# A change to a kernel

A Trainium2 kernel in raw Bass. Each change is traced through the code before it is run; then its result is given, and at the end why.

## The inputs

From the reference program:

~~~python
D_MODEL = 1024
BATCH = 1
SEQ = 256
DEPTH = 2
CHUNK = 64
D_FF = 4096
LN_EPS = 1e-5
NORM_EPS = 1e-6
H_A = 4
DK_A = 128
DV_A = 128
CONV_K = 4
A_QK = H_A * DK_A
A_V = H_A * DV_A
H_B = 4
D_B = 128
B_PREV = 8
REL_CLIP = 128
B_W = H_B * D_B
H_C = 8
HKV_C = 2
G_C = H_C // HKV_C
D_C = 64
WINDOW = 128
C_PREV = WINDOW // CHUNK
C_Q = H_C * D_C
C_KV = HKV_C * D_C
N_BRANCH = 3
IN_SPLITS = (A_QK, A_QK, A_V, H_A, H_A, A_V, B_W, B_W, B_W, C_Q, C_KV, C_KV)
D_IN = sum(IN_SPLITS)
N_EVEN = (DEPTH + 1) // 2
N_ODD = DEPTH // 2
EPS = 1e-6
ROPE_THETA = 10000.0
D_FF_2 = -(-(8 * D_MODEL) // (3 * 256)) * 256
CONV_WIDTH = D_MODEL // 2
POOL_WIDTH = D_MODEL - CONV_WIDTH
POOL_WINDOWS = (2, 4, 8, 16)
POOL_GROUP = POOL_WIDTH // len(POOL_WINDOWS)
SHORT_CONV_K = 3
EVEN_IN = 3 * CONV_WIDTH + POOL_WIDTH
HEAD_DIM = 64
NSA_WIDTH = D_MODEL // 2
NSA_HEADS = NSA_WIDTH // HEAD_DIM
NSA_KV_GROUPS = 2
GROUP_SIZE = NSA_HEADS // NSA_KV_GROUPS
KV_WIDTH = NSA_KV_GROUPS * HEAD_DIM
def setup_inputs(seed=0):
    out = dict(first_inputs(seed))
    for name, value in second_inputs(seed + 1).items():
        if name != "x":
            out[name + "_2"] = value
    return out
def setup_inputs(seed=0):
    import zlib
    import numpy as np
    out = dict(_drawn_inputs(seed))
    spreads = {}
    factors = {'b_in': 8.0,
     'a_log': 3.249,
     'gdn_norm_g': 8.0,
     'rel_bias': 8.0,
     'sinks': 8.0,
     'b_gate': 8.0,
     'q_norm_2': 8.0,
     'k_norm_2': 8.0,
     'cmp_pos_2': 6.027,
     'conf_dw_b_2': 7.311,
     'conf_ln_g_2': 4.925,
     'conf_ln_b_2': 8.0}
    for name, (base, spread) in spreads.items():
        noise = np.random.default_rng([zlib.crc32(name.encode()), seed]).standard_normal(out[name].shape)
        drawn = base * np.exp(spread * noise) if base else spread * noise
        out[name] = jnp.asarray(drawn.astype(out[name].dtype))
    for name, factor in factors.items():
        out[name] = (out[name] * factor).astype(out[name].dtype)
    return out
~~~

## The kernel

This version passes the check below. Parts that the changes do not touch are left out, as marked.

~~~python
from contextlib import ExitStack
import numpy as np
import concourse.bass as bass
from concourse import mybir
ALU = mybir.AluOpType
ACT = mybir.ActivationFunctionType
AX = mybir.AxisListType.X
F = mybir.dt.float32
R = mybir.dt.float32r
P = 128
T = 256
SKIP = False
# ... lines 13 to 59 left out
    for at, table in ((C_CM1, seen.astype(np.float32)), (C_CMB, np.where(seen, 0.0, NEG)),
                      (C_COS, np.cos(ang)), (C_SIN, np.sin(ang))):
# ... lines 62 to 86 left out
    def put(self, eng, fn, args, kw, tokens, sig=True):
# ... lines 88 to 107 left out
def build(nc, a, out, stop=None):
    with ExitStack() as ctx:
# ... lines 110 to 115 left out
        CO = sb("CO", [P, NCONST])
# ... lines 117 to 125 left out
        ST = sb("ST", [P, 64])
        PS = ctx.enter_context(nc.psum_tensor("PS", [P, 8, 512], F))
# ... lines 128 to 133 left out
        def at(off, name, shape, dt=F):
            n = 4
            for s in shape[1:]:
                n *= s
            assert off + n <= room, (name, off + n, room)
            if name not in made:
                tile = nc.alloc_sbuf_tensor_at(name, shape, dt, offset=base + off)
                made[name] = tile[tuple(slice(None) for _ in shape)]
            return made[name]
# ... lines 143 to 147 left out
        def trace(units):
            q = Queues(sems, {"sp": nc.sync.dma_start, "pool": nc.gpsimd.dma_start, "act": nc.scalar.dma_start})
            V, S, G, E = nc.vector, nc.scalar, nc.gpsimd, nc.tensor
            def pe(fn, *args, w=None, sig=False, **kw):
                return q.put("pe", fn, args, kw, w, sig=sig)
            def act(fn, *args, w=None, **kw):
                return q.put("act", fn, args, kw, w)
            def dve(fn, *args, w=None, **kw):
                return q.put("dve", fn, args, kw, w)
            def pool(fn, *args, w=None, **kw):
                return q.put("pool", fn, args, kw, w)
            cm = {n: CO[:, k * P:(k + 1) * P] for k, n in enumerate(CMAT)}
            ident = cm["ident"]
# ... lines 161 to 202 left out
            def bank():
                return free_banks.pop(0)
            def drop(b, *tok):
                free_banks.append((b, list(tok)))
# ... lines 207 to 238 left out
            def run(gen):
                for _ in gen:
                    pass
# ... lines 242 to 263 left out
            vec = {}
            vn = 0
            vec_tok = []
# ... lines 267 to 377 left out
            def out_rows(w, nk, xh, xl, xt, scale, ln, order=None):
                sts = {0: [], 1: []}
                for half in range(2):
                    bks = [bank(), bank()]
                    yield from rows(w, nk, half * 512, [(0, 512, bks)], xh, xl, xt, order)
                    for t in range(2):
                        tok = residual(half, t, bks[t][0], scale, done[t])
                        sts[t].append(stats(half, t, tok) if ln else tok)
                        if half == 1 and ln:
                            ln_finish(t, sts[t])
                            turn(t)
                if ln:
                    gbt[0] = s["xh"][1]
                else:
                    for t in range(2):
                        s["x"][t] = sts[t][1]
                        s["xh"][t] = sts[t]
                        turn(t)
# ... lines 396 to 466 left out
            def softmax_rows(sv, nh, pv, k, scale, w, sink=None):
# ... lines 468 to 479 left out
                for h in range(nh):
                    t4 = act(S.activation, pv[:, h, :], sv[:, h, :], ACT.Exp, bias=n_[:, h:h + 1], scale=scale,
# ... lines 482 to 488 left out
            def block_attention(l, q_ap, k_ap, v_ap, qk_tok, v_tok, group, k, toh, tol, res, kind, extra):
# ... lines 490 to 521 left out
                for n, h in enumerate(hs):
                    for kt in range(t + 1):
                        i = len(idx)
                        idx[h, kt] = i
                        tok = pe(E.transpose, tv[:, i, :], pv[:, n, kt * P:kt * P + P], ident,
# ... lines 527 to 530 left out
                yield
# ... lines 532 to 549 left out
                yield
            def split_out(b, r, m, nt, t0, t, toh, tol, tok):
# ... lines 552 to 554 left out
                t2 = dve(V.tensor_tensor, lo, src, hi.bitcast(F), ALU.subtract, w=[t1, tok])
                drop(b, t1, t2)
                return [t1, t2]
            def pipeline(gens, fill, each):
                live = []
                gens = list(gens)
                while gens or live:
                    new = [gens.pop(0)] if gens else []
                    keep = []
                    for n, g in enumerate(new + live):
                        if n == len(new + live) - 1:
                            fill(each)
                        try:
                            next(g)
                            keep.append(g)
                        except StopIteration:
                            pass
                    live = [g for g in keep if g not in new] + new
            def dump(OH, w):
                hh = OH[stop[1]]
                for t in range(2):
                    s["x"][t] = pool(G.tensor_tensor, X[:, t, 0:512].rearrange("p (h n) -> p h n", h=4),
# ... lines 577 to 582 left out
            def mixer1(l):
                K = 1024
# ... lines 585 to 605 left out
                r2 = pool(G.tensor_copy, RBX[:, 0:64], bcast(RBX[:, 64:65], 4, 64), w=r1)
                r3 = pool(G.tensor_copy, RBX[:, 256:384], bcast(RBX[:, 255:256], 4, 128), w=r1)
# ... lines 608 to 612 left out
                pz = pool(G.memset, QP[:, :, 0:3], 0.0)
                w_in = a["w_in"][l]
                qk = []
                for part, c0 in enumerate((2056, 2568)):
                    bks = [bank() for _ in range(4)]
                    run(cols(w_in, c0, 4, bks, xtok))
                    key = ("qb", "kb")[part]
                    for j in range(4):
                        qk.append(dve(V.tensor_scalar, QK[:, 4 * part + j, :], PS[:, bks[j][0], 0:T],
                                      vec[key, l][:, j:j + 1], 128.0 ** -0.5 if part == 0 else 1.0,
                                      ALU.add, ALU.mult, w=[done["c", j], vec_tok]))
                        drop(bks[j][0], qk[-1])
                bks = [bank(), bank()]
                run(rows(w_in, 8, 3080, [(0, 512, bks)], XTH, XTL, xtok))
# ... lines 627 to 631 left out
                bks = [bank() for _ in range(4)]
                run(cols(w_in, 3592, 4, bks, xtok))
                qc = []
                for j in range(4):
                    qc.append(dve(V.tensor_scalar, QC[:, j, :], PS[:, bks[j][0], 0:T], vec["qc", l][:, j:j + 1],
                                  None, ALU.add, w=[done["c", j], vec_tok]))
# ... lines 638 to 651 left out
                k1_ = dve(V.tensor_scalar, KC[:, 0, :], PS[:, kb_[0], 0:T], vec["kc", l], None, ALU.add,
                          w=[tk, vec_tok])
# ... lines 654 to 660 left out
                pe(E.matmul, PS[0:64, b_, 0:T], ident[:, 64:128], KC[:, 0, :], start=True, stop=True, w=[k1_, bw, co])
                tk = pe(E.matmul, PS[64:128, b_, 0:T], ident[:, 0:64], KC[:, 0, :], start=True, stop=True, sig=True)
# ... lines 663 to 668 left out
                W_ = {n: at(2048 * k, f"g{n}", [P, 4, P]) for k, n in enumerate(TL)}
# ... lines 670 to 675 left out
                def decays():
                    zt = [ready["z", 0], ready["z", 1]]
                    tb = act(S.activation, s2["BE"], BA[:, :, 0:4], ACT.Exp, scale=-1.0, w=zt)
# ... lines 679 to 681 left out
                    t1 = dve(V.tensor_tensor, s2["T1"], BA[:, :, 4:8], heads(smv["dt_bias", l], 2), ALU.add, w=[zt, sm_tok])
# ... lines 683 to 695 left out
                    t4 = dve(V.tensor_scalar, sc["T1"], sc["T1"], 0.0, None, ALU.max, w=t3)
                    t4 = dve(V.scalar_tensor_tensor, out=sc["T1"], in0=sc["T2"], scalar=2.0, in1=sc["T1"],
                             op0=ALU.mult, op1=ALU.add, w=t4)
                    tg_ = dve(V.scalar_tensor_tensor, out=s2["GG"], in0=s2["T1"], scalar=-1.0, in1=heads(EA, 2),
                              op0=ALU.mult, op1=ALU.mult, w=[t4, te])
                    ready["g"], ready["beta"] = tg_, tb
                def z_gate():
                    for t in range(2):
                        z1 = act(S.activation, Z[:, t, :], Z[:, t, :], ACT.Silu, w=ready["z", t])
                        ready["z", t] = pool(G.tensor_tensor, Z[:, t, :].rearrange("p (h n) -> p h n", h=4),
# ... lines 706 to 708 left out
                def conv_silu(j):
                    cw = [vec["conv", l, k][:, j:j + 1] for k in range(4)]
                    tc = dve(V.tensor_scalar, QX[:, j, :], QP[:, j, 3:259], cw[3], None, ALU.mult,
                             w=[ready["q", j], pz, vec_tok])
# ... lines 713 to 721 left out
                def square(pr):
                    src = QX[:, 2 * pr:2 * pr + 2, :].rearrange("p a b -> p (a b)")
                    nb["sq", pr] = act(S.activation, (SS, VN)[pr % 2], src, ACT.Square,
                                       w=[qx[pr // 2], nb.get(("mm", pr - 2))])
# ... lines 726 to 735 left out
                def roots():
                    b, _ = nb["b"]
                    t1 = act(S.activation, NR, PS[:, b, 0:16], ACT.Sqrt, bias=epsc[1e-6], w=[nb["mm", 3], epst])
                    drop(b, t1)
                    nb["rn"] = dve(V.reciprocal, NR, NR, w=t1)
                def turned():
                    b, bw = bank()
                    t1 = pe(E.transpose, PS[0:16, b, 0:P], NR, ident, w=[nb["rn"], bw], sig=True)
                    nb["rt"] = act(S.activation, NT, PS[0:16, b, 0:P], ACT.Copy, w=t1)
                    drop(b, nb["rt"])
                def norm(pr):
                    src = QX[:, 2 * pr:2 * pr + 2, :].rearrange("p a b -> p (a b)")
                    b, bw = bank()
                    for jj in range(2):
                        for t in range(2):
                            c_ = 8 * t + 2 * pr + jj
                            o_ = (2 * jj + t) * P
                            t1 = pe(E.matmul, PS[:, b, o_:o_ + P], ident[0:16, c_:c_ + 1].to_broadcast([16, P]), NT,
# ... lines 754 to 762 left out
                todo = []
                z_in = []
                def inputs_a():
                    for part in (0, None, 1, 2):
                        if part is None:
                            bks, ob = [bank(), bank()], [bank(), bank()]
                            gen = rows(w_in, 8, 1536, [(0, 8, ob), (8, 512, bks)], XTH, XTL, xtok)
                            for n, _ in enumerate(gen):
                                if n % 2:
                                    yield
# ... lines 773 to 781 left out
                            todo.append(decays)
                            todo.append(z_gate)
                            continue
                        bks = [bank() for _ in range(4)]
                        yield from cols(w_in, 512 * part, 4, bks, xtok)
                        for j in range(4 * part, 4 * part + 4):
                            ready["q", j] = act(S.activation, QP[:, j, 3:259], PS[:, bks[j % 4][0], 0:T], ACT.Identity,
                                                bias=vec["qkv", l][:, j:j + 1], w=[done["c", j % 4], vec_tok])
                            drop(bks[j % 4][0], ready["q", j])
                            if part == 2:
                                todo.insert(2 * (j - 8), lambda j=j: conv_silu(j))
                            else:
                                todo.append(lambda j=j: conv_silu(j))
                        if part == 1:
                            todo.extend(norms())
                gen = inputs_a()
                state = {"gen": gen, "spent": False}
                def fill(n):
                    for _ in range(n):
                        if not state["spent"]:
                            try:
                                next(state["gen"])
                            except StopIteration:
                                state["spent"] = True
                        if todo:
                            todo.pop(0)()
# ... lines 808 to 823 left out
                pipeline(gens, fill, 1)
                while not state["spent"]:
                    fill(1)
# ... lines 827 to 837 left out
                def branch(i, th, tl, xt):
                    n, slot = bg[i]
                    wb = a[f"w_br_{i}"][l]
                    for half in range(2):
                        hs = slice(half * 512, half * 512 + 512)
                        g = [bank(), bank()]
                        yield from rows(a["w_gate"][l], 8, n * D + half * 512, [(0, 512, g)], XTH, XTL, xtok)
# ... lines 845 to 851 left out
                        yield from rows(wb, 4, half * 512, [(0, 512, y)], th, tl, xt)
                        for t in range(2):
# ... lines 854 to 857 left out
                            if i != "b":
                                t1 = pool(G.tensor_tensor, m, m, GT[t], ALU.add, w=t1)
# ... lines 860 to 865 left out
                def others():
                    yield from branch("b", *OH["b"], lambda kt, t: res["b"])
                    yield from branch("c", *OH["c"], lambda kt, t: res["c"])
                state["gen"], state["spent"] = others(), False
                while todo:
                    fill(1)
# ... lines 872 to 874 left out
                for t in range(2):
                    ts = slice(t * P, t * P + P)
                    h4 = slice(4 * t, 4 * t + 4)
                    tx = pool(G.tensor_copy, W_["GX"], over(sc["GG"][:, h4], P), w=[tg_, oa, qn])
# ... lines 879 to 883 left out
                    t4 = act(S.activation, sc["EG"][:, h4], PS[:, b, 0:4], ACT.Exp, w=[t2, t3])
                    t5 = act(S.activation, sc["ER"][:, h4], PS[:, b, 4:8], ACT.Exp, w=t2)
                    drop(b, t3, t4, t5)
                    t6 = dve(V.tensor_tensor, sc["RE"][:, h4], sc["BE"][:, h4], sc["EG"][:, h4], ALU.mult, w=[t4, tb])
# ... lines 888 to 896 left out
                    for h in range(4):
                        td = act(S.activation, W_["DD"][:, h, :], W_["DD"][:, h, :], ACT.Exp,
                                 bias=sc["GC"][:, 4 * t + h:4 * t + h + 1], w=[t8, t3])
# ... lines 900 to 903 left out
                    for h in range(4):
                        t1 = pe(E.transpose, kv[:, h, :], QX[:, 4 + h, ts], ident, w=[qn, bw1], sig=True)
                    for h in range(4):
                        t2 = pe(E.transpose, vv[:, h, :], QX[:, 8 + h, ts], ident, w=[qx, bw2], sig=True)
                    fill(1)
# ... lines 909 to 913 left out
                    t6_ = pool(G.tensor_tensor, W_["QDT"], QX[:, 0:4, ts], W_["EGR"], ALU.mult, w=[qn, t7])
# ... lines 915 to 924 left out
                    fill(1)
                    t3 = dve(V.tensor_tensor, W_["LL"], kk, W_["DD"], ALU.mult, w=[t1, td])
                    drop(b1, t3)
                    for h in range(4):
                        t4 = dve(V.scalar_tensor_tensor, out=W_["LL"][:, h, :], in0=W_["LL"][:, h, :],
# ... lines 930 to 937 left out
                    for h in range(4):
                        t1 = pe(E.transpose, lt[:, h, :], W_["LL"][:, h, :], ident, w=[t4, bw1], sig=True)
                    for h in range(4):
                        t2 = pe(E.transpose, av[:, h, :], W_["QKD"][:, h, :], ident, w=[t5, bw2], sig=True)
                    fill(1)
# ... lines 943 to 946 left out
                    t1 = dve(V.tensor_tensor, W_["BB"], W_["LL"], heads(cm["m1"], 4), ALU.mult, w=t4)
                    tB = dve(V.scalar_tensor_tensor, out=W_["BB"], in0=W_["BB"], scalar=-1.0, in1=heads(ident, 4),
                             op0=ALU.mult, op1=ALU.add, w=t1)
                    t2 = dve(V.tensor_tensor, W_["BT"], W_["LT"], heads(cm["t1"], 4), ALU.mult, w=tl_)
                    tT = dve(V.scalar_tensor_tensor, out=W_["BT"], in0=W_["BT"], scalar=-1.0, in1=heads(ident, 4),
                             op0=ALU.mult, op1=ALU.add, w=t2)
                    msr = [None, None]
                    for n, sz in enumerate((2, 4, 8, 16, 32)):
                        ms = W_[f"MS{n % 2}"]
                        t1 = pool(G.tensor_tensor, ms, W_["LT"], heads(cm[f"t{sz}"], 4), ALU.mult, w=[tl_, msr[n % 2]])
# ... lines 957 to 962 left out
                        fill(1)
                        t3 = act(S.activation, W_["PW"], pv, ACT.Copy, w=t2)
                        drop(b, t3)
                        if sz < 32:
                            b1, bw1 = bank()
                            p1 = PS[:, b1, :].rearrange("p (h n) -> p h n", h=4)
                            for h in range(4):
                                t4 = pe(E.matmul, p1[:, h, :], W_["BT"][:, h, :], W_["PW"][:, h, :], start=True,
# ... lines 971 to 976 left out
                        if sz < 32:
                            tB = dve(V.scalar_tensor_tensor, out=W_["BB"], in0=p1, scalar=-1.0, in1=W_["BB"],
                                     op0=ALU.mult, op1=ALU.add, w=t4)
# ... lines 980 to 983 left out
                        fill(1)
# ... lines 985 to 994 left out
                    fill(1)
# ... lines 996 to 1000 left out
                    for c in range(2):
# ... lines 1002 to 1004 left out
                        else:
# ... lines 1006 to 1009 left out
                            fill(1)
# ... lines 1011 to 1026 left out
                        if not (t == 1 and c == 1):
                            fill(1)
# ... lines 1029 to 1041 left out
                    t1 = act(S.activation, sc["Z1"][:, 0:4], sc["Z1"][:, 0:4], ACT.Sqrt, bias=epsc[1e-6],
# ... lines 1043 to 1047 left out
                    fill(1)
# ... lines 1049 to 1052 left out
                while not state["spent"]:
                    fill(1)
# ... lines 1055 to 1058 left out
                run(branch("a", *OH["a"], lambda kt, t: ready["o", kt, t]))
# ... lines 1060 to 1065 left out
                run(out_rows(a["w_out"][l], 8, XTH, XTL, lambda kt, t: mt[kt, t], 1.0, True))
            def rms_turn(t):
                HN = at(80 * 1024, "HN", [P, 2, D])
                o = 40 + 2 * t
                t1 = act(S.activation, HN[:, t, :], X[:, t, :], ACT.Square, accum_out=ST[:, o:o + 1], w=s["x"][t])
                t2 = power(ST[:, o + 1:o + 2], ST[:, o:o + 1], 1.0 / D, 1e-6, t1, epst)
                t3 = []
                for half in range(2):
                    hs = slice(half * 512, half * 512 + 512)
                    t3.append(dve(V.scalar_tensor_tensor, out=HN[:, t, hs], in0=X[:, t, hs],
                                  scalar=ST[:, o + 1:o + 2], in1=s["rg"][:, hs], op0=ALU.mult, op1=ALU.mult,
                                  w=[t1, t2, s["rgt"]]))
                for k, v in to_hl(lambda k: HN[:, t, k * P:k * P + P], 8, t, XTH, XTL, 0, *t3).items():
                    s["xt"][k, t] = v
                s["rgr"] = t3
            def split_sb(src, hi, lo, w):
                t1 = act(S.activation, hi, src, ACT.Copy, w=w)
                return [t1, dve(V.tensor_tensor, lo, src, hi.bitcast(F), ALU.subtract, w=[w, t1])]
            def mixer_even():
                K = 1024
# ... lines 1086 to 1092 left out
                PL = at(38 * K, "PL", [P, 4, T])
                YC = at(42 * K, "YC", [P, 4, T])
                PW_ = at(46 * K, "PW_", [P, 4, P])
                w = a["w_in_even_2"][0]
                pw = q.dma("pool", "ld1", PW_, a["pool_w_2"][0].rearrange("g c d -> c g d"))
                pads = [pool(G.memset, CV[:, :, 0:2], 0.0), pool(G.memset, VP[:, :, 0:16], 0.0),
                        pool(G.memset, S0[:, 0:16], 0.0), pool(G.memset, S1[:, 0:16], 0.0)]
                tk, yt, todo = {}, {}, []
                def pooled(g):
# ... lines 1102 to 1110 left out
                    t2 = dve(V.scalar_tensor_tensor, out=PL[:, g, 16:T], in0=cur[:, 32:16 + T], scalar=1.0 / win,
                             in1=VP[:, g, 32:16 + T], op0=ALU.mult, op1=ALU.subtract, w=t1)
                    t3 = dve(V.tensor_tensor, PL[:, g, 0:16], cur[:, 16:32], CO[:, c0:c0 + 16], ALU.mult, w=[t1, co])
                    tk["pl", g] = [t2, dve(V.tensor_tensor, PL[:, g, 0:16], PL[:, g, 0:16], VP[:, g, 16:32],
                                           ALU.subtract, w=t3)]
                def mixed(g):
                    b, bw = bank()
                    t4 = pe(E.matmul, PS[:, b, 0:T], PW_[:, g, :], PL[:, g, :], start=True, stop=True,
                            w=[pw, tk["pl", g], bw], sig=True)
                    sc_ = vec["pool_scale"][:, g:g + 1]
                    t5 = act(S.activation, YTH[:, 4 + g, :], PS[:, b, 0:T], ACT.Copy, scale=sc_, w=t4)
                    t6 = dve(V.scalar_tensor_tensor, out=YTL[:, 4 + g, :], in0=PS[:, b, 0:T], scalar=sc_,
                             in1=YTH[:, 4 + g, :].bitcast(F), op0=ALU.mult, op1=ALU.subtract, w=[t4, t5])
                    drop(b, t5, t6)
                    yt[4 + g] = [t5, t6]
                def convolved(j):
                    cw = [vec["conva", k][:, j:j + 1] for k in range(3)]
                    t1 = dve(V.tensor_scalar, YC[:, j, :], CV[:, j, 2:2 + T], cw[2], None, ALU.mult,
                             w=[tk[2, j], pads, vec_tok])
# ... lines 1130 to 1133 left out
                for part in (3, 1, 2, 0):
                    bks = [bank() for _ in range(4)]
                    for _ in cols(w, 512 * part, 4, bks, xtok):
                        for _ in range(2):
                            if todo:
                                todo.pop(0)()
                    for j in range(4):
# ... lines 1141 to 1153 left out
                        if part == 2:
                            todo.append(lambda j=j: convolved(j))
                        elif part == 3:
                            todo.append(lambda j=j: pooled(j))
                            if j:
                                todo.append(lambda j=j: mixed(j - 1))
                            if j == 3:
                                todo.append(lambda j=j: mixed(j))
                run(out_rows(a["w_out_even_2"][0], 8, YTH, YTL, lambda kt, t: yt[kt], 1.0, False, [4, 6, 0, 2]))
            def mixer_odd():
                K = 1024
                W1 = [at(16 * K * n, f"W1{n}", [P, 16, 256]) for n in range(2)]
                OTH, OTL = at(32 * K, "OTH", [P, 8, T], R), at(40 * K, "OTL", [P, 8, T], R)
                RT = [at(48 * K + 3584 * n, f"RT{n}", [P, 14, 64]) for n in range(2)]
                FB = [at((32 + 4 * n) * K, f"FB{n}", [P, 16, 2, 32]) for n in range(2)]
                RO = [at(56 * K + 3584 * n, f"RO{n}", [P, 14, 64]) for n in range(2)]
                TM = [at(int(63.5 * K) + 1792 * n, f"TM{n}", [P, 14, 32]) for n in range(2)]
                GH = at(40 * K, "GH", [P, 2, 2, 2, 4, 32])
                G1 = at(int(83.5 * K), "G1", [64, 2, 256])
                VV = at(int(67.5 * K), "VV", [P, 3, 2, P])
                ZC = at(int(70.5 * K), "ZC", [P, 4, 30 + T])
                ZA = at(int(75.5 * K), "ZA", [P, 4, T])
                SG_ = at(int(79.5 * K), "SGc", [P, 4, T])
                ZN = at(int(83.5 * K), "ZN", [P, 512])
# ... lines 1178 to 1191 stand in the diff
                MS = SX[:, 304:336]
                w = a["w_in_odd_2"][0]
# ... lines 1194 to 1200 stand in the diff
                      pool(G.tensor_copy, NW[:, 10:12, :], heads(smv["k_norm"][:, 64:128], 2), w=sm_tok)]
                zc, zt, todo = [], {}, []
                def conv(k, j):
                    cw = vec["dw", k][:, j:j + 1]
                    if k == 0:
                        zt[j] = dve(V.tensor_scalar, ZA[:, j, :], ZC[:, j, 0:T], cw,
                                    vec["conf_b"][:, j:j + 1], ALU.mult, ALU.add, w=[zc, zp, vec_tok])
# ... lines 1208 to 1218 stand in the diff
                    return bks
                rt = {0: [], 1: []}
                vt = {0: [], 1: []}
                ro = {0: [], 1: []}
                bks = project(512, 512)
                for t in range(2):
                    pv = PS[:, bks[t][0], :].rearrange("p (x g d) -> p x g d", x=4, d=64)
                    t1 = act(S.activation, RT[t][:, 12:14, :], pv[:, 0], ACT.Copy, w=done[t])
                    t2 = act(S.activation, VV[:, 2, t, :], PS[:, bks[t][0], 128:256], ACT.Copy, w=done[t])
                    t3 = act(S.activation, RT[t][:, 8:10, :], pv[:, 2], ACT.Copy, w=done[t])
                    t4 = act(S.activation, VV[:, 0, t, :], PS[:, bks[t][0], 384:512], ACT.Copy, w=done[t])
                    drop(bks[t][0], t4)
                    rt[t] += [t1, t3]
                    vt[t] += [t2, t4]
# ... lines 1233 to 1244 left out
                def rotate(t, h0, h1, normed, *w):
# ... lines 1246 to 1250 left out
                    t1 = act(S.activation, ms, ms, ACT.Sqrt, bias=epsc[1e-6], scale=1.0 / 64, w=[t1, epst])
# ... lines 1252 to 1258 left out
                    t2 = pool(G.tensor_tensor, ta, x2, si_, ALU.mult, w=[t1, co, ro[0]])
                    t3 = dve(V.tensor_tensor, y1, x1, co_, ALU.mult, w=t1)
                    t5 = pool(G.tensor_tensor, tb, x1, si_, ALU.mult, w=[t1, ro[0]])
                    t4 = dve(V.tensor_tensor, y1, y1, ta, ALU.subtract, w=[t2, t3])
                    t6 = dve(V.tensor_tensor, y2, x2, co_, ALU.mult, w=t1)
                    t7 = dve(V.tensor_tensor, y2, y2, tb, ALU.add, w=[t5, t6])
                    ro[t] += [t4, t7]
                    return [t4, t7]
# ... lines 1267 to 1276 left out
                fm = [pool(G.memset, FB[n], 0.0, w=s["x"][1]) for n in range(2)]
                for t in range(2):
                    kd.append(pool(G.tensor_copy, KD2[:, t], RO[t][:, 8:12, :].unsqueeze(2).to_broadcast([P, 4, 2, 64]),
                                   w=ro[t]))
                for part, c0 in ((1, 1816), (0, 1304)):
                    bks = [bank() for _ in range(4)]
                    run(cols(w, c0, 4, bks, xtok))
                    for j in range(4):
                        src = PS[:, bks[j][0], 0:T]
                        if part == 1:
                            t1 = act(S.activation, SG_[:, j, :], src, ACT.Sigmoid, w=done["c", j])
                            sg = t1
                        else:
                            t1 = dve(V.tensor_tensor, ZC[:, j, 30:30 + T], src, SG_[:, j, :], ALU.mult,
# ... lines 1291 to 1300 stand in the diff
                                  ACT.Copy, w=done[t]))
                    drop(bks[t][0], rq[t])
                fb = []
                for n in range(2):
                    b, bw = bank()
                    for g in range(2):
                        t1 = pe(E.transpose, PS[:, b, g * P:g * P + P], PRS[:, n, g].rearrange("p b d -> p (b d)"),
                                ident, w=[rd[n], bw], sig=True)
                    base_ = PS[:, b, 0:256]
                    src = bass.AP(base_.tensor, base_.offset, [list(base_.ap[0]), [1, 16], [P, 2], [8, 15]])
                    po = vec["cmp_pos"][:, 16 * n:16 * n + 16].unsqueeze(2).unsqueeze(3).to_broadcast([P, 16, 2, 15])
                    t2 = dve(V.tensor_tensor, FB[n][:, :, :, 0:15], src, po, ALU.add, w=[t1, fm[n], vec_tok])
                    drop(b, t2)
                    fb.append(t2)
                g1 = []
                for n in range(2):
                    b, bw = bank()
                    for j in range(16):
                        t1 = pe(E.matmul, PS[0:64, b, 0:256], FB[n][:, j].rearrange("p g n -> p (g n)"),
# ... lines 1320 to 1325 stand in the diff
                def features(t, src, dst, wt):
                    b, bw = bank()
                    for k in range(4):
                        t1 = pe(E.transpose, PS[:, b, k * P:k * P + P], src(k), ident, w=[wt, bw], sig=True)
                    t2 = act(S.activation, dst[:, :, t * P:t * P + P], PS[:, b, :].rearrange("p (k n) -> p k n", k=4),
                             ACT.Copy, w=[t1, thid])
                    drop(b, t2)
                    qkt.append(t2)
                b, bw = bank()
                for n in range(2):
                    for m in range(2):
                        c0 = 64 * (2 * n + m)
                        t1 = pe(E.transpose, PS[:, b, c0:c0 + 64], G1[:, n, m * P:m * P + P], ident[0:64, 0:64],
                                w=[g1[n], bw], sig=True)
                gh = [act(S.activation, GH[:, n, m],
                          PS[:, b, 64 * (2 * n + m):64 * (2 * n + m) + 64].rearrange("p (g i) -> p g i", g=2)
                          .unsqueeze(2).to_broadcast([P, 2, 4, 32]), ACT.Copy, w=t1)
# ... lines 1343 to 1355 left out
                for i in range(4):
                    r = slice(32 * i, 32 * i + 32)
                    t2 = act(S.activation, VCB[r, i], PS[r, b, 128:256].rearrange("p (g d) -> p g d", g=2), ACT.Copy,
                             w=[t1, vz])
                    vcc.append(t2)
                kr = PS[:, b, 0:128].rearrange("p (g d) -> p g d", g=2)
                t3 = act(S.activation, KCN[:, :, 0, :], kr, ACT.Square, w=[t1, thid])
                ms = MS[:, 24:26]
                t3 = dve(V.tensor_reduce, ms, KCN[:, :, 0, :], AX, ALU.add, w=t3)
                t3 = act(S.activation, ms, ms, ACT.Sqrt, bias=epsc[1e-6], scale=1.0 / 64, w=[t3, epst])
                t3 = dve(V.reciprocal, ms, ms, w=t3)
                t4 = dve(V.tensor_tensor, KCN[:, :, 0, :], kr, over(ms, 64), ALU.mult, w=[t3, t1])
                drop(b, t2, t4)
                t4 = dve(V.tensor_tensor, KCN[:, :, 0, :], KCN[:, :, 0, :], heads(smv["k_norm"][:, 128:192], 2),
                         ALU.mult, w=[t4, sm_tok])
                t4 = dve(V.tensor_copy, KCN[:, :, 1, :], KCN[:, :, 0, :], w=t4)
                b, bw = bank()
                for g in range(2):
                    t1 = pe(E.transpose, PS[:, b, g * P:g * P + P], KCN[:, g].rearrange("p c d -> p (c d)"), ident,
                            w=[t4, bw], sig=True)
# ... lines 1376 to 1382 left out
                def compressed(n, t, par):
                    PCM = PCMS[n % 2]
# ... lines 1385 to 1390 left out
                    t2 = dve(V.tensor_tensor, PCM, sv, heads(CO[:, C_CMB + 32 * t:C_CMB + 32 * t + 32], 4), ALU.add,
                             w=[t1, pcr.get(n - 2), ro[0], ro[1], co])
# ... lines 1393 to 1396 left out
                    for i in range(4):
                        t4 = act(S.activation, PCM[:, i, :], PCM[:, i, :], ACT.Exp, bias=m_[:, i:i + 1], scale=0.125, w=t3)
                    yield
                    t4 = dve(V.tensor_tensor, PCM, PCM, heads(CO[:, C_CM1 + 32 * t:C_CM1 + 32 * t + 32], 4), ALU.mult, w=t4)
                    t5 = dve(V.tensor_reduce, su, PCM, AX, ALU.add, w=t4)
# ... lines 1402 to 1406 left out
                    t6 = pe(E.transpose, PS[:, b, 0:P], PCM.rearrange("p h n -> p (h n)"), ident, w=[t5, bw], sig=True)
                    t7 = act(S.activation, PTC[:, n, :], PS[:, b, 0:P], ACT.Copy, w=t6)
# ... lines 1409 to 1411 left out
                    yield
                ot = {0: [], 1: []}
                def item(t, hs, k):
# ... lines 1415 to 1420 left out
                    for x in range(2):
# ... lines 1422 to 1424 left out
                        for n, h in enumerate(hs):
# ... lines 1426 to 1429 left out
                            t1 = pe(E.matmul, o_[:, t * P:t * P + P], ident, cm["causal"], start=False, stop=True,
# ... lines 1431 to 1447 left out
                    yield
                    pt = PB[k % 2]
                    tp = []
                    for x in range(2):
# ... lines 1452 to 1454 left out
                        for n in range(2):
                            for kt in range(t + 1):
                                t1 = pe(E.transpose, PS[:, b, i * P:i * P + P], pv[:, x, n, kt * P:kt * P + P], ident,
# ... lines 1458 to 1463 left out
                    yield
                    nc_, tc = ptc[t, par]
                    b, bw = bank()
                    for n, h in enumerate(hs):
# ... lines 1468 to 1470 left out
                            for kt in range(t + 1):
                                c0 = (x * 2 * (t + 1) + n * (t + 1) + kt) * P
                                pe(E.matmul, o_, VV[:, x, kt, 64 * g:64 * g + 64], pt[:, c0:c0 + P],
                                   start=x == 0 and kt == 0, stop=False, w=[tp, vt[0], vt[1], bw])
                        i = h // 2
                        t1 = pe(E.matmul, o_, VCB[:, i, g, :], PTC[:, nc_, :],
                                start=False, stop=True, w=[tc, vcc], sig=True)
                    ot[t].append(split_out(b, 64 * par, 64, 2, hs[0] // 2, t, OTH, OTL, t1))
                    yield
# ... lines 1480 to 1489 stand in the diff
                                w=[zt[j], bw], sig=True)
                    o = 44 + 8 * t
                    t2 = dve(V.bn_stats, ST[:, o:o + 6], PS[:, b, :], w=t1)
# ... lines 1493 to 1511 stand in the diff
                    raise Stage()
            def store():
                toks = [q.dma("sp", "st", out[0, t * P:(t + 1) * P, :], X[:, t, :], s["x"][t]) for t in range(2)]
                q.wait("sp", toks[-1])
            try:
                for l in range(2 if not SKIP else 0):
                    load_gb(a["ln1_g"][l:l + 1, :], a["ln1_b"][l:l + 1, :])
                    if l == 0:
                        s["next"] = "x"
                        x_turn(0)
                        x_turn(1)
                    s["next"] = "x"
                    ffn(a["w_ff1_in"][l], a["w_ff1_in"][l], a["w_ff1_out"][l], 0, 4096, 4096, xtok, 0.5, True, f"a{l}")
                    finish_here(f"a{l}")
                    s["next"] = "x"
# ... lines 1527 to 1532 left out
                    s["next"] = "x" if l == 0 else "rms"
# ... lines 1534 to 1543 left out
                for i in range(2):
                    s["next"] = "rms"
# ... lines 1546 to 1549 left out
                    s["next"] = "rms" if i == 0 else ""
# ... lines 1551 to 1563 left out
        def _(e):
            q.play("sp", e)
        @block.gpsimd
        def _(e):
            q.play("pool", e)
        @block.scalar
        def _(e):
            q.play("act", e)
        @block.vector
        def _(e):
            q.play("dve", e)
        @block.tensor
        def _(e):
            q.play("pe", e)
_INS = ['x', 'ln1_g', 'ln1_b', 'w_ff1_in', 'w_ff1_out', 'w_in', 'b_in', 'conv_w', 'a_log', 'dt_bias',
# ... lines 1579 to 1582 left out
        'conf_dw_2', 'conf_dw_b_2', 'conf_ln_g_2', 'conf_ln_b_2', 'w_out_odd_2']
# ... lines 1584 to 1598 left out
~~~

## The check

Each version is built for the chip and then run in the instruction-level simulator with its race detector on. The run must end, and the outputs must be finite and agree with the reference within bounds. A version can fail by a data race, a semaphore race, a deadlock, NaN or inf, wrong values, a read of memory that it has not written, or a refusal by the build. The simulator fills memory that was never written with NaN and refuses most reads of bytes that still belong to an earlier tile. The race detector takes semaphore waits and drains, with what follows from them, as order. Queue order serves between TensorE's matmuls and transposes, except in the row-tile case below; on another engine it does not order a compute instruction's write after an earlier compute instruction's read, whatever the distance. It also counts as data races, when nothing orders them, two engines on one PSUM bank and 32-partition quadrant, reads included; two matmuls from different row tiles of one tiling mode into one bank and quadrant; and two Pool instructions in which different Q7 cores both read or both write the same 16 partitions, the cores being counted from each operand's start partition. A wait on an engine's compute instruction covers its earlier compute instructions. Most reads of SBUF or PSUM bytes last written under another tensor's name are refused, padding included.

## Change 1, to the kernel above

~~~diff
--- before.py
+++ after.py
@@ -1178,14 +1178,14 @@
                 ZS = at(int(85.5 * K), "ZS", [P, 4, T])
                 PRS = at(int(89.5 * K), "PRS", [P, 2, 2, 2, 64])
                 W2 = at(int(91.5 * K), "W2", [P, 2, 2, 64])
-                VCB = at(int(85.5 * K), "VCB", [P, 4, 2, 64])
+                VCB = at(int(79.5 * K), "VCB", [P, 4, 2, 64])
                 QTT, KTT = at(0, "QTT", [P, 4, T]), at(4 * K, "KTT", [P, 4, T])
                 PA = [at((8 + 4 * n) * K, f"PA{n}", [P, 1024]) for n in range(2)]
                 PB = [at((16 + 4 * n) * K, f"PB{n}", [P, 1024]) for n in range(2)]
                 KD2 = at(44 * K, "KD2", [P, 2, 4, 2, 64])
                 KCN = at(28 * K, "KCN", [P, 2, 2, 64])
                 KCT = at(29 * K, "KCT", [P, 2, 32])
-                PTC = at(int(29.5 * K), "PTC", [P, 4, P])
+                PTC = at(int(81.5 * K), "PTC", [P, 4, P])
                 PCMS = [at(48 * K + 512 * n, f"PCM{n}", [P, 4, 32]) for n in range(2)]
                 NW = GB[:, 1, 0:768].rearrange("p (h d) -> p h d", d=64)
                 GA = SX[:, 256:304].rearrange("p (t h k) -> p t h k", t=2, k=3)
@@ -1194,7 +1194,6 @@
                 w1 = [q.dma("pool", f"ld{1 + n}", W1[n], a["cmp_w1_2"][0, n].rearrange("(j p) n -> p j n", p=P), s["xt"][7, 1], s["x"][1])
                       for n in range(2)]
                 w2 = q.dma("pool", "ld3", W2, a["cmp_w2_2"][0].rearrange("k (m p) d -> p k m d", p=P), s["x"][1])
-                vz = pool(G.memset, VCB, 0.0, w=[s["xt"][7, 0], s["xt"][7, 1]])
                 zp = pool(G.memset, ZC[:, :, 0:30], 0.0, w=s["x"][1])
                 nw = [pool(G.tensor_copy, NW[:, 0:8, :], heads(smv["q_norm"], 8), w=[sm_tok]),
                       pool(G.tensor_copy, NW[:, 8:10, :], heads(smv["k_norm"][:, 0:64], 2), w=sm_tok),
@@ -1208,11 +1207,31 @@
                     else:
                         zt[j] = dve(V.scalar_tensor_tensor, out=ZA[:, j, :], in0=ZC[:, j, k:k + T], scalar=cw,
                                     in1=ZA[:, j, :], op0=ALU.mult, op1=ALU.add, w=zt[j])
-                def fill(n):
-                    n = int(4 * n)
+                def taps(n):
                     for k, j in todo[:n]:
                         conv(k, j)
                     del todo[:n]
+                DG = [at(24 * K + 512 * n, f"DG{n}", [P, P]) for n in range(8)]
+                used = {}
+                def conv_pe():
+                    b, bw = bank()
+                    for j in range(2):
+                        for k in range(31):
+                            n = 31 * j + k
+                            dg = pool(G.tensor_tensor, DG[n % 8], ident, vec["dw", k][:, j:j + 1].to_broadcast([P, P]),
+                                      ALU.mult, w=[thid, used.get(n - 8), vec_tok])
+                            used[n] = pe(E.matmul, PS[:, b, j * T:j * T + T], DG[n % 8], ZC[:, j, k:k + T],
+                                         start=k == 0, stop=k == 30, w=[dg, zc, zp, bw], sig=True)
+                            yield
+                    for j in range(2):
+                        zt[j] = act(S.activation, ZA[:, j, :], PS[:, b, j * T:j * T + T], ACT.Identity,
+                                    bias=vec["conf_b"][:, j:j + 1], w=[used[n], zc, vec_tok])
+                    drop(b, zt[1])
+                cpe = conv_pe()
+                def fill(n):
+                    taps(3)
+                    for _ in range(n):
+                        next(cpe, None)
                 def project(c0, wd):
                     bks = [bank(), bank()]
                     run(rows(w, 8, c0, [(0, wd, bks)], XTH, XTL, xtok))
@@ -1291,10 +1310,11 @@
                                      w=[done["c", j], sg, zp])
                             zc.append(t1)
                         drop(bks[j][0], t1)
-                todo += [(k, j) for k in range(31) for j in range(4)]
+                vz = pool(G.memset, VCB, 0.0, w=zc)
+                todo += [(k, j) for k in range(31) for j in (2, 3)]
                 bks = [bank(), bank()]
                 for _ in rows(w, 8, 0, [(0, 512, bks)], XTH, XTL, xtok):
-                    fill(0.25)
+                    taps(2)
                 rq = []
                 for t in range(2):
                     rq.append(act(S.activation, RT[t][:, 0:8, :], PS[:, bks[t][0], :].rearrange("p (h d) -> p h d", d=64),
@@ -1320,6 +1340,7 @@
                                 W1[n][:, j, :], start=j == 0, stop=j == 15, w=[fb[n], w1[n], bw], sig=j == 15)
                     g1.append(act(S.activation, G1[:, n, :], PS[0:64, b, 0:256], ACT.Gelu_apprx_tanh, w=t1))
                     drop(b, g1[n])
+                    taps(9)
                     rotate(n, 0, 8, 8, rq[n])
                 thid = t1
                 qkt = []
@@ -1480,10 +1501,11 @@
                 items = [(t, hs) for t in range(2) for hs in ([0, 2], [4, 6], [1, 3], [5, 7])]
                 small_ = [compressed(n, t, par) for n, (t, par) in enumerate(((0, 0), (0, 1), (1, 0), (1, 1)))]
                 big_ = [item(t, hs, k) for k, (t, hs) in enumerate(items)]
-                pipeline([small_[0], big_[0], small_[1], big_[1], small_[2], big_[2], small_[3]] + big_[3:], fill, 2)
-                fill(31)
                 cf = {}
-                for t in range(2):
+                def conformer(t):
+                    if t == 0:
+                        taps(31)
+                        run(cpe)
                     b, bw = bank()
                     for j in range(4):
                         t1 = pe(E.transpose, PS[:, b, j * P:j * P + P], ZA[:, j, t * P:t * P + P], ident,
@@ -1493,19 +1515,25 @@
                     t2 = dve(V.bn_aggr, ST[:, o + 6:o + 8], ST[:, o:o + 6], w=t2)
                     t3 = power(ST[:, o:o + 1], ST[:, o + 7:o + 8], 1.0, 1e-6, t2, epst)
                     t4 = dve(V.tensor_scalar, ZN, PS[:, b, :], ST[:, o + 6:o + 7], ST[:, o:o + 1],
-                             ALU.subtract, ALU.mult, w=[t2, t3, cf.get(0)])
+                             ALU.subtract, ALU.mult, w=[t2, t3, cf.get("zn")])
                     drop(b, t4)
+                    yield
                     b, bw = bank()
                     for j in range(4):
                         t1 = pe(E.transpose, PS[:, b, j * P:j * P + P], ZN[:, j * P:j * P + P], ident,
                                 w=[t4, bw], sig=True)
+                    cf["zn"] = t1
                     for j in range(4):
                         t5 = act(S.activation, ZS[:, j, t * P:t * P + P], PS[:, b, j * P:j * P + P], ACT.Silu,
                                  bias=vec["conf_lb"][:, j:j + 1], scale=vec["conf_lg"][:, j:j + 1], w=[t1, vec_tok])
                     drop(b, t5)
                     ts = slice(t * P, t * P + P)
                     cf[t] = split_sb(ZS[:, :, ts], OTH[:, 4:8, ts], OTL[:, 4:8, ts], t5)
-                run(out_rows(a["w_out_odd_2"][0], 8, OTH, OTL, lambda kt, t: ot[t] if kt < 4 else cf[t], 1.0, False))
+                    yield
+                pipeline([small_[0], big_[0], small_[1], big_[1], small_[2], big_[2], small_[3]] + big_[3:6]
+                         + [conformer(0), conformer(1)] + big_[6:], fill, 7)
+                run(out_rows(a["w_out_odd_2"][0], 8, OTH, OTL, lambda kt, t: ot[t] if kt < 4 else cf[t], 1.0, False,
+                             [4, 6, 0, 2]))
             YH = PP = PT = SC = None
             def finish_here(name):
                 if stop == name:
~~~

### Trace

1. The diff, hunk by hunk.
 - Layout: `VCB` moves from 85.5K to 79.5K (2K). `PTC` moves from 29.5K to 81.5K (2K).
 - The early `vz` memset is removed.
 - `fill` is split. `taps(n)` issues DVE taps, `conv_pe` does j = 0, 1 on TensorE through eight 512-byte `DG` tiles at 24K and one PSUM bank, and `fill(n)` does three taps and n steps of `cpe`.
 - `vz` returns with `w=zc`. `todo` now covers j = 2, 3 only, 62 entries, and the row loop uses `taps(2)`.
 - `taps(9)` is added per n before `rotate`.
 - The LayerNorm tail becomes the generator `conformer(t)` with two yields, placed inside `pipeline` after `big_[5]`. The ZN guard changes from `cf.get(0)` to `cf.get("zn")`.
 - `out_rows` gains the order `[4, 6, 0, 2]`.

2. Do the moved VCB and PTC collide? `SG_` is 4·256·4 = 4096 bytes, so it covers 79.5K to 83.5K, and the two new tiles take its halves exactly. SG's only printed readers are the DVE products into ZC, whose tokens form `zc`. `pool(G.memset, VCB, 0.0, w=zc)` is issued after both parts, so it follows those reads. The older `HN` (80K to 88K) overlaps too. Its transposes precede the projection matmuls on TensorE, and each `zc` product waits for its projection. VCB is zeroed whole, then partly filled with `w=[t1, vz]`, and read after `vcc`. PTC[:, n, :] is written whole by `t7` after `t6`, which waits for a DVE `t5` issued long after the ZC products. Both moves are ordered.

3. Are ZS and ZN free in mid-pipeline? ZS at 85.5K to 89.5K no longer shares bytes with VCB, and PRS begins at 89.5K. ZN at 83.5K shares with G1, whose last readers are the TensorE transposes before `gh`. ZN's first write waits, through `bn_stats`, for a later TensorE transpose, and a wait on that covers the earlier ones. PTC ends at 83.5K, where ZN starts.

4. `conv_pe`: are DG and its bank safe? DG spans 24K to 28K, inside W1[1] (16K to 32K) and below KCN at 28K; PB ends at 24K. The first write waits for `thid`, the last W1 matmul. Reuse at n = 8 waits for `used[0]`, at n = 61 for `used[53]`. DG[n % 8] is written whole before its matmul reads it. Pool touches only SBUF here.
 The bank is taken at the first step and held. j = 0 fills columns 0 to 255 (n = 0..30). At n = 31 `start=True` clears the bank's written bits. The Trainium skill's PSUM page says that clears bits, not data, and j = 0 needs no further accumulation, so its sums survive. The final ACT reads wait for `used[61]`; the loop variable `n` is 61 there. The bank is dropped with `zt[1]`, which is after `zt[0]` on ACT.

5. Is the convolution finished before ZA is read? `conformer(0)` calls `taps(31)` and `run(cpe)` first. Taps issued before it: 18 from the two `taps(9)`, three for each of ten pipeline fills before its own, if every such iteration fills once, plus the row loop's. That is at least 48 of 62, leaving at most 14, under 31. Its transposes wait for `zt[j]`. Nothing is missing.

6. Does the new ZN guard hold? Previously the loop ran t = 0 entirely before t = 1, and `cf.get(0)` gave t = 1 a token after t = 0's reads of ZN. The new order depends on `pipeline`, which iterates `enumerate(new + live)`: the newly popped generator runs first, older ones afterwards.
 The list is s0, b0, s1, b1, s2, b2, s3, b3, b4, b5, c0, c1, b6, b7.
 - Trip 1: new = s0, live is empty.
 - Trip 11: new = c0. It issues ZA transposes, statistics and `t4` writing ZN for t = 0, then stops at its first yield. It is put last in `live`.
 - Trip 12: new = c1 and runs first. It issues its statistics and its own `t4` writing the same ZN. At that moment `cf["zn"]` is unset, because c0 sets it only after its first yield. So `cf.get("zn")` is None and the wait is empty.
 - Still trip 12: the older items run, then c0 resumes and issues `E.transpose(... ZN[:, j * P:j * P + P] ...)` with `w=[t4, bw]`, where `t4` is c0's own.
 - Trip 13: c1 resumes and transposes ZN again.
 ZN is one [P, 512] tile, so both generators use the same bytes.

7. Could another wait order c0's reads against c1's write? For read before write, c1's `t4` waits on `t2`, `t3` and nothing of c0's second stage. Those follow c1's ZA transposes, which stand before c0's ZN transposes on TensorE. No order results.
 For write before read, TensorE would need a wait on DVE at or after c1's `t4`, direct or through another engine. Between the two, b5's third stage issues matmuls waiting for `tp`, `vt[0]`, `vt[1]`, `tc`, `vcc` and a bank; `tp` was made in trip 11. c1's bank is appended at the tail by `drop`, while b5 and c0 pop from the head, so that token would be met only with a nearly empty list. The `fill(7)` before c0 finds `cpe` exhausted and `todo` empty. The items' left-out lines are not decisive for c0's own wait list. So no printed wait orders the pair: DVE writes ZN while TensorE may read it.
 If some unseen wait did order the write first, c0 would transpose t = 1's normalised rows into t = 0's, giving finite wrong values. No ordering by these waits gives the right program.

8. Remaining places. OTH[:, 4:8] (36K to 40K, formerly FB[1]) and OTL[:, 4:8] (44K to 48K, formerly KD2) are written after conformer TensorE work that follows the FB matmuls and KD2 transposes. The `ST` columns differ for t = 0 and 1. `[4, 6, 0, 2]` is the order the even mixer already uses.

9. Weighing: the moved tiles, DG ring and accumulation bank close. The ZN reuse does not: the guard is looked up before it is set, in the same pipeline trip. The unordered DVE write against the TensorE read is expected to be reported first; wrong values for the first 128 rows would be the alternative. Forecast: a data race on ZN.

Verdict before the run: it fails with a data race (chance of passing: 4 in 100).

### Result

The version failed with a data race.

~~~text
RaceCondition: Single-core race (core 0)
WRITE(ZN_136) without proper synchronization with prior op READ(ZN_136) which is PE instruction #10466, but this WRITE is only synchronized with PE instructions through #10455.
Prior Instruction I-23540 :  PE Matmult wait:S[s_dve]>=1790 out=[dt.float32@PS_set+3072:[[4096, 128], [1, 128]]] in=[dt.float32@CO_set:[[2624, 128], [1, 128]], dt.float32@ZN_136_set:[[512, 128], [1, 128]]] start_tensor_calc=True stop_tensor_calc=True is_transpose=True tile_size=(128, 128) tile_position=(0, 0)  update:S[s_pe]++1
Current Instruction I-11022 : DVE TensorScalarPtr wait:S[s_dve]>=1794 out=[dt.float32@ZN_136_set:[[512, 128], [1, 512]]] in=[dt.float32@PS_set+1536:[[4096, 128], [1, 512]], dt.float32@ST_set+58:[[64, 128], [1, 1]], dt.float32@ST_set+52:[[64, 128], [1, 1]]] op0=AluOpType.subtract reverse0=False op1=AluOpType.mult reverse1=False apply_transpose=False is_tensor_scalar_addr=False is_scalar_tensor_tensor=False is_tensor_tensor_scan=False negate_second_output=False  update:S[s_dve]++1
~~~

## Trying a fix

Steps 6 and 7 found it. PE #10466, `wait:S[s_dve]>=1790`, is `conformer(0)`'s transpose of `ZN`; the DVE write uses `ST` columns 58 and 52, hence t = 1, ordered only through PE #10455. `conformer(1)` must start after `cf["zn"]` is set; spacing the generators keeps both stages.

~~~diff
--- before.py
+++ after.py
@@ -1532,5 +1532,5 @@
                     yield
                 pipeline([small_[0], big_[0], small_[1], big_[1], small_[2], big_[2], small_[3]] + big_[3:6]
-                         + [conformer(0), conformer(1)] + big_[6:], fill, 7)
+                         + [conformer(0), big_[6], conformer(1), big_[7]], fill, 7)
                 run(out_rows(a["w_out_odd_2"][0], 8, OTH, OTL, lambda kt, t: ot[t] if kt < 4 else cf[t], 1.0, False,
                              [4, 6, 0, 2]))
~~~

`conformer(0)` starts in trip 11 and resumes in trip 12, where it transposes `ZN` and sets `cf["zn"]`. `conformer(1)` starts in trip 13, so its write waits for those reads, and each half keeps its own rows. All eight items still run, in order and no closer together than `big_[3:6]`. The remaining risk is a left-out guard or bank count, or a second race that the first one hid; a pass is likely. Chance of passing: 88 in 100.

The patched version passed the check.

The pass confirms that `conformer(1)` now finds `cf["zn"]` set and that the new order brings no fault the check sees; the patched version was not run on a chip. The patch cures the fault: the write of `ZN` waits for t = 0's reads. It keeps both stages and gives up starting the two `conformer` generators in adjacent trips. The guard still depends on the order of the list. No run tested the other hunks alone.

## Why change 1 failed

Only semaphore waits order the two engines, as the Trainium skill's overview states, and a guard token orders nothing unless it is stored before it is looked up. Before the change the loop finished t = 0 first, so at t = 1 `cf.get(0)` held a token that followed t = 0's reads of `ZN`.

A chip could be harmed: the same page calls unsynchronised access to the same memory a real hazard, and t = 0 could transpose t = 1's rows (not run).

The trace in hindsight. The forecast was right. Steps 6 and 7 decided it, and both hold.

Recounted: the tile spans, ten fills before `conformer(0)`, 48 taps and at most 14 left, and 53 for the ring all agree. The failing run settles the open point in step 7: no left-out line orders the write after the read. The patched version changes only the order of the list and passes, which fits the trip count of step 6. The alternative of wrong values did not show in a run.

To carry over. When a sequential loop becomes interleaved generators, check whether a guard token stored in a dictionary is set before the next generator looks it up; a missing key silently gives no wait on the shared tile.
